# A change to a kernel

A Trainium2 kernel in raw Bass. Each change is traced through the code before it is run; then its result is given, and at the end why.

## The inputs

From the reference program:

~~~python
D_MODEL = 1024
BATCH = 1
SEQ = 512
DEPTH = 1
POOL_WINDOWS = (2, 4, 8, 16)
POOL_GROUPS = len(POOL_WINDOWS)
POOL_WIDTH = D_MODEL // 2
POOL_GW = POOL_WIDTH // POOL_GROUPS
N_HEADS = 16
HEAD_DIM = 64
N_KV_GROUPS = 2
HPG = N_HEADS // N_KV_GROUPS
NSA_WIDTH = N_HEADS * HEAD_DIM
KV_WIDTH = N_KV_GROUPS * HEAD_DIM
CMP_LEN = 32
CMP_STRIDE = 16
CMP_HIDDEN = 256
SEL_BLOCK = 64
N_SEL = 16
WINDOW = 512
Q_BLOCK = 64
SEL_BONUS = 1e4
NEG_INF = -1e30
ROPE_THETA = 10000.0
D_FF = 4 * D_MODEL
RMS_EPS = 1e-6
IN_SIZES = (POOL_WIDTH, NSA_WIDTH, KV_WIDTH, KV_WIDTH, KV_WIDTH, KV_WIDTH, KV_WIDTH, KV_WIDTH, 3 * N_HEADS, 2 * D_MODEL)
N_IN = sum(IN_SIZES)
IN_SPLITS = tuple(int(v) for v in np.cumsum(IN_SIZES)[:-1])
N_FOX_HEADS = 8
N_SB_HEADS = 8
FOX_WIDTH = N_FOX_HEADS * HEAD_DIM
SB_WIDTH = N_SB_HEADS * HEAD_DIM
N_GROUPS = 4
EXPERTS_PER_GROUP = 4
N_EXPERTS = N_GROUPS * EXPERTS_PER_GROUP
TOP_K_EXPERTS = 2
D_FF_EXPERT = D_MODEL // 2
Q_BLOCK_2 = 128
N_MOD = 6
def setup_inputs(seed=0):
    out = dict(first_inputs(seed))
    for name, value in second_inputs(seed + 1).items():
        if name != "x":
            out[name + "_2"] = value
    return out
def setup_inputs(seed=0):
    import zlib
    import numpy as np
    out = dict(_drawn_inputs(seed))
    spreads = {}
    factors = {'pe_k': 8.0,
     'pe_v': 2.815,
     'ada_b_2': 3.143,
     'norm1_g_2': 8.0,
     'b_forget_2': 8.0,
     'norm2_g_2': 4.841,
     'router_group_b_2': 64.0,
     'router_expert_b_2': 8.0,
     'final_g_2': 7.649}
    for name, (base, spread) in spreads.items():
        noise = np.random.default_rng([zlib.crc32(name.encode()), seed]).standard_normal(out[name].shape)
        drawn = base * np.exp(spread * noise) if base else spread * noise
        out[name] = jnp.asarray(drawn.astype(out[name].dtype))
    for name, factor in factors.items():
        out[name] = (out[name] * factor).astype(out[name].dtype)
    return out
~~~

## The kernel

This version passes the check below. Parts that the changes do not touch are left out, as marked.

~~~python
from contextlib import ExitStack
import numpy as np
import concourse.bass as bass
from concourse import mybir
F32 = mybir.dt.float32
F32R = mybir.dt.float32r
BF16 = mybir.dt.bfloat16
I32 = mybir.dt.int32
U32 = mybir.dt.uint32
ALU = mybir.AluOpType
ACT = mybir.ActivationFunctionType
AX = mybir.AxisListType.X
S = 512
# ... lines 14 to 16 left out
NRAW = 5
# ... lines 18 to 27 left out
VG_MIX, VG_MLP, VG_FIN, V_PS, VG1, VG2, V_C, V_BF = 0, 8, 16, 24, 28, 36, 44, 52
# ... lines 29 to 31 left out
    def up(self, *keys):
        self.n += self.step
        for k in keys:
            self.at[k] = self.n
        return self.sem, self.step
# ... lines 37 to 53 left out
class Psum:
# ... lines 55 to 58 left out
        self.ring, self.last = {}, [None] * 8
    def take(self, key, banks):
        self.ring[banks] = self.ring.get(banks, 0) + 1
        i = banks[self.ring[banks] % len(banks)]
        self.bank[key], self.prev[key] = i, self.last[i]
        self.last[i] = key
        return self.aps[i]
    def __getitem__(self, key):
        return self.aps[self.bank[key]]
def flat(a):
    return a.rearrange("p a b -> p (a b)")
def hif(ap):
    return ap.bitcast(F32)
def make_plan(t):
    plan = []
    def whole(name, kind="split"):
        plan.extend((name, u, kind) for u in range(t[name].shape[0]))
# ... lines 76 to 90 left out
    ada = 0
# ... lines 92 to 117 left out
def build_program(nc, t, ctx):
# ... lines 119 to 127 left out
    RAW = sb("RAW", [128, NRAW, 1024])
    X = sb("X", [128, 8, S])
    M = sb("M", [128, 8, S])
    PB = sb("PB", [128, 2, 1280])
    TB = sb("TB", [128, 3, 1280])
    PC = sb("PC", [128, 4, S])
    TAB = sb("TAB", [128, 2, S])
    VV = sb("VV", [128, 2, S])
    TMP = sb("TMP", [128, 4, S])
    identf = sb("identf", [128, 128])
    rotT = sb("rotT", [128, 128])
    onesf = sb("onesf", [128, 128])
# ... lines 140 to 147 left out
    vecs = sb("vecs", [128, 64])
    modt = sb("modt", [128, 48])
    gsc = sb("gsc", [128, 32])
    small = sb("small", [128, 64])
# ... lines 152 to 162 left out
    ps = Psum([ctx.enter_context(nc.psum_tensor(f"ps{i}", [128, 512], F32))[:, :] for i in range(8)])
    P = mark("pe_done")
    HI = mark("act_weights_hi")
    A = mark("act_done")
    LOV = mark("dve_weights_lo")
    V = mark("dve_done")
    LOP = mark("pool_weights_lo")
    G = mark("pool_done")
# ... lines 171 to 177 stand in the diff
    YS = [mark(f"unit_rows_stored{i}", 16) for i in range(2)]
    XE = [mark(f"extra_rows_landed{i}", 16) for i in range(2)]
    YE = [mark(f"extra_rows_stored{i}", 16) for i in range(2)]
    GAT = [mark(f"token_rows_landed{i}", 16) for i in range(4)]
    OUT = mark("out_stored", 16)
    EXTRA = mark("extra_units_over")
    plan, moe0, always = make_plan(t)
    IDX = {(name, u): n for n, (name, u, _) in enumerate(plan)}
    raws = [RAW[:, i, :] for i in range(NRAW)] + [RAW2[:, i, :] for i in range(8)]
    raws += [flat(M[:, 2 * j:2 * j + 2, :]) for j in range(4)] + [flat(PC[:, 2:4, :]), TB[:, 2, 0:1024]]
    NWIDE = NRAW + 14
    wide = [NWIDE - 1, NWIDE - 2] + list(range(NRAW, NRAW + 8)) + [(moe0 + i) % NRAW for i in range(NRAW)]
    wide += list(range(NRAW + 8, NWIDE - 2))
    LANDED = [mark(f"raw_landed{i}", 16) for i in range(NWIDE)]
    slot, raw_prev, held = {}, {}, {}
    spl, spl_prev, sheld, lo_by = {}, {}, {}, {}
    for n, (name, u, kind) in enumerate(plan):
        r = slot[n] = n % NRAW if n < moe0 else wide[(n - moe0) % NWIDE]
        raw_prev[n], held[r] = held.get(r), n
        if kind == "split":
# ... lines 198 to 202 left out
    LOADS, SPLITS = [[] for _ in plan], [[] for _ in plan]
    nl, nsp = 2, 2
    for n in range(len(plan)):
        end = always if n < always else len(plan)
# ... lines 207 to 210 left out
        while nsp <= min(n + NSPL - 1, end - 1):
            if plan[nsp][2] == "split":
# ... lines 213 to 218 left out
    def hi_half(act, n):
        act.wait_ge(*LANDED[slot[n]](n))
        if spl_prev[n] is not None:
            act.wait_ge(*P(("fed", spl_prev[n])))
        act.activation(RS[:, spl[n], 0, :], raws[slot[n]], ACT.Copy).then_inc(*HI.up(n))
    def lo_half(eng, n, mark):
        s = spl[n]
        eng.wait_ge(*HI(n))
        eng.tensor_tensor(RS[:, s, 1, :], raws[slot[n]], hif(RS[:, s, 0, :]), ALU.subtract).then_inc(*mark.up(n))
    def splits_act(act, n):
        for i in SPLITS[n]:
            hi_half(act, i)
    def splits_dve(dve, n):
        for i in SPLITS[n]:
            if lo_by[i] == "dve":
                lo_half(dve, i, LOV)
# ... lines 235 to 239 left out
    NR = small[:, 32:56]
    SQ2 = PB[:, 0, 0:512]
    Kz = M[:, :, :].rearrange("p (b g r) n -> p b g r n", b=2, g=2)
# ... lines 243 to 251 left out
    SCW = [PB[:, 1, 0:512], PB[:, 1, 512:1024]]
    gts = GTS.rearrange("p (i h b) -> p i h b", i=4, b=3)
    mcb = MCB.rearrange("p (i n) -> p i n", i=4)
# ... lines 255 to 261 stand in the diff
    VA = [VV[:, 0, :], VV[:, 1, :], TAB[:, 0, :], TAB[:, 1, :]]
    FB = [TMP[:, 0, :], TMP[:, 1, :]]
    ABT = TMP[:, :, :].rearrange("p a n -> p (a n)")[:, 0:1280]
    RW, RK, IO = flat(VBK[:, :, :])[:, 0:160], flat(KCZ[:, :, :])[:, 0:64], flat(VBK[:, :, :])[:, 160:288]
    G2, GF, G2B = flat(TAB[:, :, :]), flat(VV[:, :, :]), flat(TMP[:, 2:4, :])
# ... lines 267 to 273 left out
    GU = [PC[:, 0, :], PC[:, 1, :]]
    OB = [[flat(PC[:, 0:2, :]), flat(PC[:, 2:4, :])], [flat(TMP[:, 0:2, :]), flat(TMP[:, 2:4, :])],
          [PB[:, 0, 0:1024], PB[:, 1, 0:1024]], [TB[:, 0, 0:1024], TB[:, 1, 0:1024]]]
    GM_VECS = lambda base, k: vecs[:, base + k:base + k + 1]
    FIN = {i: [QKV[i - 1]] if i > 5 else [QKV[3], QKV[4]] if i == 5 else [QKV[i - 2]] for i in range(2, 15)}
    RB = (0, 1, 2, 3, 4, 5, 6)
# ... lines 280 to 288 left out
    def extra_units(eng, own, body):
# ... lines 290 to 292 left out
        before = [m.n for m in own]
# ... lines 294 to 297 left out
        with eng.Else():
            eng.nop()
            for m, n in zip(own, before):
                if m.n > n:
                    eng.sem_inc(m.sem, m.n - n)
    def tensor(pe):
        ps.restart()
        def take(key, banks=ALL8):
            b = ps.take(key, banks)
            if ps.prev[key] is not None:
                pe.wait_ge(*freed(ps.prev[key]))
            return b
        def dense(name, u, R, k0, K, ready=None, banks=ALL8):
# ... lines 311 to 313 left out
            for m in range(8 // K):
# ... lines 315 to 327 left out
                if m == 8 // K - 1:
                    last.then_inc(*P.up(key, ("fed", n)))
                else:
                    last.then_inc(*P.up(key))
        def dense_rows(name, R, banks, ready=None):
            for u in range(4):
# ... lines 334 to 336 left out
                for kk in range(2):
                    k = 2 * u + kk
                    wh, wl = (RS[:, s, x, kk * 512:kk * 512 + 512] for x in (0, 1))
                    for i in range(4):
# ... lines 341 to 347 left out
                        if k == 7 and i == 3:
                            last.then_inc(*P.up((name, i), ("fed", n)))
                        elif k == 7:
                            last.then_inc(*P.up((name, i)))
                        elif kk == 1 and i == 3:
                            last.then_inc(*P.up(("fed", n)))
# ... lines 354 to 357 left out
        def row_sums(key, acc, banks=ALL8):
# ... lines 359 to 362 left out
        def spread(key, j, banks=ALL8):
            b = take(key, banks)
            pe.wait_ge(*V(("dg", key)))
            pe.matmul(b[:, :], onesf[:, :], TMP[:, j, :], start=True, stop=True).then_inc(*P.up(key))
# ... lines 367 to 390 left out
        def compress_in():
            for kv in range(2):
                b = take(("ch", kv), B67)
                pe.wait_ge(*V(("cmp", kv)))
                for c in range(4):
                    n = IDX["w_c", kv * 4 + c]
                    pe.wait_ge(*LANDED[slot[n]](n))
# ... lines 398 to 401 left out
                    last.then_inc(*P.up(("fed", n), ("ch", kv)))
# ... lines 403 to 443 left out
        for i, u in enumerate(QKV):
            dense("w_qkv", u, RH, 0, 8, (lambda k: V(("h", k))) if i == 0 else None, RB6)
            if i == 1:
                pe.wait_ge(*LD["onesf"](0))
# ... lines 448 to 450 left out
                pe.wait_ge(*LD["identf"](0))
# ... lines 452 to 464 left out
        def attend(tag, N, head, needs, values, start, odd_bank):
# ... lines 466 to 481 left out
            for n in range(N + 3):
# ... lines 483 to 497 left out
                if 1 <= n <= N:
                    m = n - 1
                    for j in (0, 1, 3, 2):
# ... lines 501 to 503 left out
                        for ii in range(j, 4):
                            if j == 0:
                                pe.wait_ge(*V((tag + "pt", m, ii)))
                            last = pe.transpose(ps.aps[bi][:, o + 128 * (ii - j):o + 128 * (ii - j) + 128],
                                                PB[:, m % 2, OFF[ii] + 128 * j:OFF[ii] + 128 * j + 128],
                                                identf[:, :])
                        if j != 1:
                            last.then_inc(*P.up((tag + "tp", m, bi)))
        def nsa_start(m):
            if m % 4 == 0:
                pr = m // 4
                b = take(("o", pr), (7,))
                pe.wait_ge(*V("vbk"))
                pe.wait_ge(*A(("ev", ("cb", pr // 2))))
                pe.matmul(b[:, :], VBK[:, 2 * (pr // 4) + pr % 2, :], PC[:, pr // 2, :], start=True, stop=False,
                          skip_group_check=True)
# ... lines 520 to 532 left out
        def second_u(u):
            b = take(("yp", u))
            pe.wait_ge(*V(("uc", u)))
            pe.matmul(b[:, :], WP[:, 128 * u:128 * u + 128], UC, start=True, stop=True).then_inc(*P.up(("yp", u)))
        for m in range(8):
            if m >= 4:
                dense("w_u", m - 4, RH, 0, 8)
                if m == 4:
                    pe.wait_ge(*LD["wp"](0))
# ... lines 542 to 547 left out
        second_u(3)
        for m in range(8):
            dense("w_ga", m, RH, 0, 8)
            if m % 2 == 1:
# ... lines 552 to 573 stand in the diff
                if f == m == 0:
# ... lines 575 to 589 stand in the diff
        row_sums(("rms", 4), SQ2)
        spread(("rmsb", 4), 3)
        spread(("rmsb", 3), 2)
        for u in range(4):
# ... lines 594 to 598 left out
        def fox_start(m):
            if m % 2 == 0:
                take(("fo", m // 2), (7,))
# ... lines 602 to 604 left out
        attend("f", 8, lambda n: (QA[:, n // 2, :], M[:, n, :]),
# ... lines 606 to 612 left out
        def sb_scores(n):
            bs = [take(("z", n, x), (sets[n % 2][x],)) for x in range(3)]
            if n == 0:
                pe.wait_ge(*A(("ev", ("w2_kb", 3))))
            for j in (0, 1, 3, 2):
                x, o = SBP[j]
                w = 512 - 128 * j
                last = pe.matmul(bs[x][:, o:o + w], KB[:, n // 2, 128 * j:128 * j + 128], M[:, n, 128 * j:512],
                                 start=(o == 0), stop=False, skip_group_check=True)
            last.then_inc(*P.up(("z", n)))
        def sb_suffix(m):
            SPt = PB[:, m % 2, :]
            pe.wait_ge(*G(("mk", m)))
            for j in (0, 1, 3, 2):
# ... lines 627 to 629 left out
                pe.matmul(b[:, o:o + w], ntri[:, :], SPt[:, PACK[j]:PACK[j] + w], start=False, stop=False,
                          skip_group_check=True)
# ... lines 632 to 634 left out
                last = pe.matmul(b[:, o:o + 128], identb[:, :], maskt[:, :], start=False, stop=True,
                                 skip_group_check=True)
                if j != 1:
                    last.then_inc(*P.up(("su", m, x)))
        def sb_values(n):
            b = take(("so", n // 2), (6, 7))
            for j in range(4):
                for m in (n - 3, n - 2):
# ... lines 643 to 647 left out
                    last = pe.matmul(b[r0:r0 + 64, 128 * j:512], VA[j][:, 64 * m:64 * m + 64],
                                     TB[:, m % 3, PACK[j]:PACK[j] + 512 - 128 * j], start=(j == 0), stop=False,
                                     skip_group_check=True)
# ... lines 651 to 675 left out
        pe.wait_ge(*LD["rw"](0))
# ... lines 677 to 694 left out
        for ii in range(4):
            last = pe.matmul(b[:, 64:80], onesb[:, :], MB[:, 16 * ii:16 * ii + 16], start=False, stop=(ii == 3),
                             skip_group_check=True)
# ... lines 698 to 715 left out
        def up(u, name, bi):
            d = XH[u % 2]
            b = take((name, u), (bi,))
            for c in range(4):
                n = IDX[name, (u, c)]
                s = spl[n]
                pe.wait_ge(*HI(n))
                for kk in range(2):
                    k = 2 * c + kk
                    if k in (0, 4) and name == "w_gate":
                        pe.wait_ge(*V(("xh", u, k // 4)))
                    xh, xlo = (d[:, x, k // 4, 128 * (k % 4):128 * (k % 4) + 128] for x in (0, 1))
                    wh, wl = (RS[:, s, x, 512 * kk:512 * kk + 512] for x in (0, 1))
                    pe.matmul(b[:, :], xh, wh, start=(k == 0), stop=False)
                    pe.matmul(b[:, :], xlo, wh, start=False, stop=False)
                    if kk == 0:
                        pe.wait_ge(*lo(n))
                    last = pe.matmul(b[:, :], xh, wl, start=False, stop=(k == 7))
                last.then_inc(*P.up(("fed", n), (name, u)))
        def down(u):
# ... lines 736 to 738 left out
            for c in range(4):
# ... lines 740 to 752 left out
                last.then_inc(*P.up(("fed", n), ("dn", u, 1)))
# ... lines 754 to 774 left out
    def scalar(act):
# ... lines 776 to 780 left out
        def root(key, col, src=None):
            act.wait_ge(*P(key))
            act.activation(NR[:, col:col + 4], ps[key][:, 0:4], ACT.Sqrt, bias=small[:, 0:1], scale=1.0 / D).then_inc(
                *A.up(("ev", key)))
        act.dma_start(vecs[:, :], t["vecs"]).then_inc(*LD["vecs"].up(0))
        act.wait_ge(*LD["vecs"](0))
# ... lines 787 to 799 left out
        def cmp_front(Q):
            W = SCW[Q % 2]
            if Q == 0:
                act.wait_ge(*P(("fed", IDX["w_c", 7])))
# ... lines 804 to 882 left out
        act.dma_start(WP, t["w_pool"]).then_inc(*LD["wp"].up(0))
        act.dma_start(ICT, t["ict"]).then_inc(*LD["ict"].up(0))
# ... lines 885 to 887 left out
        def scaled_y(u):
            evict(("yp", u), PC[:, u, :], scale=GM_VECS(V_PS, u))
        for m in range(8):
            if m >= 4:
                splits_act(act, IDX["w_u", m - 4])
                if m > 4:
                    scaled_y(m - 5)
            splits_act(act, IDX["w_gb", m])
            sigmoid("w_gb", m)
            if m % 2 == 1:
                splits_act(act, IDX["w_nsa", m - 1])
                splits_act(act, IDX["w_nsa", m])
        scaled_y(3)
        act.wait_ge(*P(("fed", IDX["w_nsa", 7])))
        for u in range(4):
            act.wait_ge(*A(("ev", ("yp", u))))
            act.activation(RA[:, 0, u, :], PC[:, u, :], ACT.Copy).then_inc(*A.up(("yh", u)))
        def merged_hi(k, tag):
            act.wait_ge(*G((tag + "sum", k)))
            act.activation(RH[:, 0, k, :], M[:, k, :], ACT.Copy).then_inc(*A.up((tag, k)))
        for m in range(8):
            splits_act(act, IDX["w_ga", m])
            sigmoid("w_ga", m)
            if m == 7:
                act.wait_ge(*P(("fed", IDX["w_ga", 7])))
                for k in range(6):
                    merged_hi(k, "mg")
            if m % 2 == 1:
                splits_act(act, IDX["w_pp", m // 2])
        for k in (6, 7):
            merged_hi(k, "mg")
        for m in range(8):
            splits_act(act, IDX["w_out", m])
            act.wait_ge(*V(("ev", ("w_out", m))))
            if m == 0:
                square("sq2a", 0, RST)
                act.wait_ge(*P(("fed", IDX["w_pp", 3])))
            else:
                if m >= 3:
                    act.wait_ge(*(V(("sq2", m - 2)) if m - 2 == 7 else G(("sq2", m - 2))))
                elif m == 1:
# ... lines 929 to 945 stand in the diff
                if f == m == 0:
                    root(("rms", 2), 0)
                    evict(("rmsb", 2), RST)
                i = m % 2
                act.wait_ge(*P(("w_ff1", 8 * f + m)))
                if f == 0 and m < 2:
                    act.wait_ge(*V(("sq2", 7)))
                else:
                    act.wait_ge(*V(("ev", ("w_ff1", 8 * f + m - 2))))
                act.activation(TMP[:, i, :], ps["w_ff1", 8 * f + m], ACT.Relu).then_inc(*A.up(("relu", 8 * f + m)))
                act.wait_ge(*V(("ff", 8 * f + m)))
# ... lines 957 to 969 stand in the diff
                    act.wait_ge(*V(("ev", ("w_ff2", 24 + m))))
                    if m == 0:
                        act.wait_ge(*V(("ff", 31)))
# ... lines 973 to 986 stand in the diff
        for k in range(8):
            act.wait_ge(*V(("h2w", k)))
            act.activation(RH[:, 0, k, :], TMP[:, k % 4, :], ACT.Identity, bias=modt[:, k:k + 1]).then_inc(
                *A.up(("h2", k)))
        def fin_z(name, u, scale, free):
            act.wait_ge(*P((name, u)))
            if free is not None:
                act.wait_ge(*free)
# ... lines 995 to 1000 stand in the diff
        splits_act(act, IDX["w2_fa", 0])
        act.wait_ge(*V(("h2", 7)))
        evict(("w2_fa", 0), TMP[0:8, 0, :], ACT.Identity, slice(0, 8), bias=vecs[0:8, V_BF:V_BF + 1], also=["fy"])
# ... lines 1004 to 1008 left out
        act.activation(TMP[0:8, 1, :], TMP[0:8, 1, :], ACT.Ln, bias=small[0:8, 1:2]).then_inc(*A.up("fln"))
        act.wait_ge(*V("fscan"))
        act.dma_start(t["nf"], TMP[0:8, 3, :]).then_inc(*LD["nf"].up(0))
        for u in range(4):
            splits_act(act, IDX["w2_ka", u])
            fin_z("w2_ka", u, 1.0, V("kz2") if u == 0 else None)
        for u in range(4):
            splits_act(act, IDX["w2_va", u])
# ... lines 1017 to 1022 left out
        for u in range(4):
            splits_act(act, IDX["w2_qb", u])
            fin_z("w2_qb", u, 0.125, P(("fpv", 7)) if u == 0 else None)
        for u in range(4):
            splits_act(act, IDX["w2_kb", u])
            evict(("w2_kb", u), KB[:, u, :])
        def sb_logs(n):
# ... lines 1030 to 1039 left out
            act.activation(ABT, ABT, ACT.Ln, bias=small[:, 1:2]).then_inc(*A.up(("absln", n)))
# ... lines 1041 to 1061 left out
        def gate(name, m):
# ... lines 1063 to 1065 left out
            elif m >= 4:
                act.wait_ge(*G(("mg2sum", m - 4)))
            elif m == 0:
# ... lines 1069 to 1071 left out
        for m in range(0, 8, 2):
            for name in ("w2_ga", "w2_gb"):
                for mm in (m, m + 1):
                    splits_act(act, IDX[name, mm])
                    gate(name, mm)
                if name == "w2_ga":
                    splits_act(act, IDX["w2_fox", m // 2])
                else:
                    if m == 6:
                        act.wait_ge(*P(("fed", IDX["w2_gb", 7])))
                        for k in range(6):
                            merged_hi(k, "mg2")
                    splits_act(act, IDX["w2_sb", m // 2])
        act.dma_start(RW, t["rw"]).then_inc(*LD["rw"].up(0))
        act.dma_start(RK, t["rk"]).then_inc(*LD["rk"].up(0))
        act.dma_start(IO, t["io"]).then_inc(*LD["io"].up(0))
        for k in (6, 7):
            merged_hi(k, "mg2")
        one_row = lambda a: a.rearrange("(o n) -> o n", o=1).broadcast_to([128, 1024])
        for m in range(8):
            splits_act(act, IDX["w2_out", m])
# ... lines 1093 to 1095 left out
            else:
                if m >= 3:
                    act.wait_ge(*G(("sq5", m - 2)))
                elif m == 1:
                    act.wait_ge(*G(("mg2sum", 7)))
# ... lines 1101 to 1107 stand in the diff
        for k in range(8):
            act.wait_ge(*V(("htw", k)))
            act.activation(M[:, k, :], M[:, k, :], ACT.Identity, bias=modt[:, 24 + k:25 + k]).then_inc(*A.up(("ht", k)))
        evict("logits", TMP[0:20, 0, :], ACT.Identity, slice(0, 20), bias=vecs[0:20, V_BF + 1:V_BF + 2])
# ... lines 1112 to 1117 left out
        def load_x(u):
# ... lines 1119 to 1121 left out
            elif u < 16 or u >= 18:
# ... lines 1123 to 1133 left out
        def tiles(name, u):
            for c in range(4):
                splits_act(act, IDX[name, (u, c)])
# ... lines 1137 to 1165 left out
        act.activation(small[:, 24:25], small[:, 1:2], ACT.Sqrt).then_inc(*A.up("root0"))
        def normed(i):
            act.wait_ge(*V(("q3", i)))
            act.activation(OB[i][0], OB[i][0], ACT.Copy, scale=small[:, 16 + i:17 + i]).then_inc(*A.up(("q4", i)))
        for i in range(4):
            act.wait_ge(*V(("y2", i)))
            act.activation(OB[i][1], OB[i][0], ACT.Square, accum_out=small[:, 16 + i:17 + i]).then_inc(*A.up(("q1", i)))
# ... lines 1173 to 1177 left out
    def vector(dve):
        def tt(out, a, b, op, *keys):
            dve.tensor_tensor(out, a, b, op).then_inc(*V.up(*keys))
        def after(*keys):
            for k in keys:
                dve.wait_ge(*V(k))
# ... lines 1184 to 1190 left out
        dve.memset(small[:, 0:1], EPS).then_inc(*V.up("eps"))
        dve.memset(small[:, 1:2], 1.0).then_inc(*V.up("const"))
# ... lines 1193 to 1226 left out
        def blocks(u):
# ... lines 1228 to 1241 left out
            for lp in range(16):
                o = FP[kv][:, lp * 62:lp * 62 + 62].rearrange("p (g n) -> p g n", g=2)
                dve.tensor_scalar(o, F2[:, :, 2 * lp:2 * lp + 481:16], PE2[:, kv * 16 + lp:kv * 16 + lp + 1], None,
                                  ALU.add).then_inc(*V.up(("cmp", kv)))
# ... lines 1246 to 1265 left out
        def compress_out():
            for kv in range(2):
# ... lines 1268 to 1275 left out
                if kv == 0:
                    dve.wait_ge(*P(("ck", 0)))
                    dve.tensor_copy(T0, ps["ck", 0][:, 0:62]).then_inc(*V.up(("ev", ("ck", 0))))
                    dve.wait_ge(*LD["ctb"](0))
# ... lines 1280 to 1327 left out
        for i, u in enumerate(QKV):
# ... lines 1329 to 1335 left out
            elif i == 1:
                row_root(("rms", 1))
                dve.wait_ge(*LD["identf"](0))
                after(("rr", ("rms", 1)))
                diagonal(("rmsb", 1), 0, 3)
                for h in range(2):
                    dve.memset(M[:, 4 * h:4 * h + 4, :], 0.0).then_inc(*V.up("kzero"))
# ... lines 1343 to 1415 left out
        def pooled(u):
# ... lines 1417 to 1429 left out
            if u == 0:
                dve.wait_ge(*LD["ict"](0))
# ... lines 1432 to 1435 left out
        for m in range(8):
# ... lines 1437 to 1439 left out
            splits_dve(dve, IDX["w_gb", m])
            scaled_gate("w_gb", m)
            if m % 2 == 1:
                for mm in (m - 1, m):
                    splits_dve(dve, IDX["w_nsa", mm])
                    merge_first(("w_nsa", mm), "w_gb", mm, "mg")
        for u in range(4):
            dve.wait_ge(*A(("yh", u)))
            tt(RA[:, 1, u, :], PC[:, u, :], hif(RA[:, 0, u, :]), ALU.subtract, ("ya", u))
        def merged_lo(k, tag):
            if k % 2 == 0:
                dve.wait_ge(*A((tag, k)))
                tt(RH[:, 1, k, :], M[:, k, :], hif(RH[:, 0, k, :]), ALU.subtract, (tag, k))
        for m in range(8):
            splits_dve(dve, IDX["w_ga", m])
# ... lines 1455 to 1458 left out
            if m % 2 == 1:
                splits_dve(dve, IDX["w_pp", m // 2])
# ... lines 1461 to 1464 left out
        def residual(name, u, m):
            dve.wait_ge(*P((name, u)))
            tt(X[:, m, :], X[:, m, :], ps[name, u], ALU.add, ("ev", (name, u)))
        def last_square(tag, prev):
            dve.wait_ge(*A((tag + "a", 7)))
            dve.wait_ge(*prev)
            tt(RST, RST, TMP[:, 1, :], ALU.add, (tag, 7))
        for m in range(8):
            splits_dve(dve, IDX["w_out", m])
# ... lines 1474 to 1477 left out
                last_square("sq2", G(("sq2", 6)))
            dve.wait_ge(*A(("ha", m)))
            dve.scalar_tensor_tensor(RA[:, 1, m, :], X[:, m, :], GM_VECS(VG_MLP, m), hif(RA[:, 0, m, :]), ALU.mult,
# ... lines 1481 to 1496 stand in the diff
                i = m % 2
                splits_dve(dve, IDX["w_ff1", x])
                if x == 0:
# ... lines 1500 to 1507 left out
                tt(TMP[:, 2 + i, :], TMP[:, i, :], ps["w_ff1", x], ALU.mult, ("ev", ("w_ff1", x)))
                after(("ev", ("w_ff1", x)))
                tt(TMP[:, 2 + i, :], TMP[:, 2 + i, :], RST, ALU.mult, ("ff", x))
                if i == 0:
# ... lines 1512 to 1521 stand in the diff
                dve.scalar_tensor_tensor(gsc[:, 8:16], modt[:, 32:40], small[:, 1:2], vecs[:, VG2:VG2 + 8], ALU.add,
                                         ALU.mult).then_inc(*V.up("g2s"))
                after("g1s")
                tt(gsc[:, 16:24], gsc[:, 0:8], vecs[:, VG_FIN:VG_FIN + 8], ALU.mult, "ggs")
            for m in range(8):
                splits_dve(dve, IDX["w_ff2", 8 * f + m])
                residual("w_ff2", 8 * f + m, m)
                if f == 3 and m == 7:
                    last_square("sq3", G(("sq3", 6)))
                if f == 3 and m:
                    dve.wait_ge(*A(("sq4a", m)))
                    if m > 1:
# ... lines 1534 to 1540 stand in the diff
        after(("rr", ("rms", 3)))
        tt(NR[:, 4:8], NR[:, 0:4], NR[:, 0:4], ALU.mult, "n2a")
        after("n2a")
        dve.wait_ge(*P(("rms", 4)))
# ... lines 1545 to 1552 left out
        for k in range(8):
            j = k % 4
            if k == 0:
                dve.wait_ge(*P(("rmsb", 4)))
                after("ggs")
            elif k == 2:
                dve.wait_ge(*P(("rmsb", 3)))
            elif k >= 4:
                dve.wait_ge(*A(("h2", k - 4)))
            dve.scalar_tensor_tensor(TMP[:, j, :], X[:, k, :], gsc[:, 16 + k:17 + k], ps["rmsb", 4], ALU.mult,
                                     ALU.mult).then_inc(*V.up(("h2w", k), ("ev", ("rmsb", 4))))
            dve.wait_ge(*A(("h2", k)))
            dve.scalar_tensor_tensor(RH[:, 1, k, :], TMP[:, j, :], modt[:, k:k + 1], hif(RH[:, 0, k, :]), ALU.add,
                                     ALU.subtract).then_inc(*V.up(("h2", k)))
        for k in range(8):
            dve.scalar_tensor_tensor(X[:, k, :], X[:, k, :], GM_VECS(VG_FIN, k), ps["rmsb", 3], ALU.mult,
                                     ALU.mult).then_inc(*V.up(("x2", k), ("ev", ("rmsb", 3))))
        for u in range(4):
            splits_dve(dve, IDX["w2_qa", u])
        splits_dve(dve, IDX["w2_fa", 0])
# ... lines 1573 to 1576 left out
        tt(TMP[0:8, 2, :], TMP[0:8, 0, :], TMP[0:8, 1, :], ALU.add, "fsp")
# ... lines 1578 to 1580 left out
        dve.tensor_tensor_scan(TMP[0:8, 3, :], TMP[0:8, 2, :], TMP[0:8, 0, :], 0.0, ALU.add, ALU.add).then_inc(
# ... lines 1582 to 1591 left out
                dve.tensor_copy(VA[i], ps[name, i]).then_inc(*V.up(("ev", (name, i))))
# ... lines 1593 to 1601 left out
        def sb_softplus(n):
# ... lines 1603 to 1605 left out
            for x, o, w in SEGS:
                dve.scalar_tensor_tensor(PB[:, n % 2, o:o + w], ps["z", n, x][:, 0:w], 0.0, ABT[:, o:o + w], ALU.max,
                                         ALU.add).then_inc(*V.up(("sps", n)))
# ... lines 1609 to 1631 left out
        for m in range(8):
            splits_dve(dve, IDX["w2_out", m])
            dve.wait_ge(*P(("w2_out", m)))
            dve.scalar_tensor_tensor(X[:, m, :], ps["w2_out", m], modt[:, 16 + m:17 + m], X[:, m, :], ALU.mult,
                                     ALU.add).then_inc(*V.up(("ev", ("w2_out", m))))
            if m == 7:
                last_square("sq5", G(("sq5", 6)))
        dve.wait_ge(*LD["g2r"](0))
        dve.wait_ge(*LD["g2b"](0))
# ... lines 1641 to 1695 left out
        dve.wait_ge(*LD["rk"](0))
# ... lines 1697 to 1719 left out
        dve.tensor_tensor_scan(xi, xe, xa, 0.0, ALU.add, ALU.add).then_inc(*chain())
# ... lines 1721 to 1733 left out
        dve.wait_ge(*LD["io"](0))
# ... lines 1735 to 1809 left out
        dve.wait_ge(*LD["gfb"](0))
        for i in range(4):
            A_, B_ = OB[i]
            dve.wait_ge(*GAT[i](1))
            for hf in range(2):
                h = slice(512 * hf, 512 * hf + 512)
                dve.wait_ge(*P(("xr", i, hf)))
                dve.scalar_tensor_tensor(A_[:, h], A_[:, h], WK[:, 0, i:i + 1], ps["xr", i, hf], ALU.mult,
                                         ALU.add).then_inc(*V.up(("y1", i)))
            after(("y1", i))
            dve.scalar_tensor_tensor(A_, B_, WK[:, 1, i:i + 1], A_, ALU.mult, ALU.add).then_inc(*V.up(("y2", i)))
# ... lines 1821 to 1823 left out
    def gpsimd(pool):
        def tt(out, a, b, op, *keys):
            pool.tensor_tensor(out, a, b, op).then_inc(*G.up(*keys))
# ... lines 1827 to 1959 left out
        pool.wait_ge(*LD["gfb"](0))
# ... lines 1961 to 1963 left out
    def sync(sp):
        def late(n):
            name, (u, c), _ = plan[n]
            j = u - 16
            if j not in unit_of:
                unit_of[j] = sp.value_load(EXI[0:1, j:j + 1], min_val=0, max_val=15)
            return t[name][bass.ds(unit_of[j], 1), c, :, :].rearrange("a p n -> (a p) n")
        def load(n):
            name, u, _ = plan[n]
            r, before = slot[n], raw_prev[n]
            if before is None and r >= NRAW:
                if r < NRAW + 8:
                    sp.wait_ge(*P(("w2_sb", 7)))
                elif r < NRAW + 12:
                    sp.wait_ge(*P(("hr", 3, 1)))
# ... lines 1979 to 1984 stand in the diff
                sp.wait_ge(*lo(before))
            if n >= always:
                src = late(n)
            elif n >= moe0:
# ... lines 1989 to 1991 left out
            sp.dma_start(raws[r], src).then_inc(*LANDED[r].up(n))
# ... lines 1993 to 1996 left out
        def const(name, dst):
            sp.dma_start(dst, t[name]).then_inc(*LD[name].up(0))
        unit_of = {}
        for i in range(4):
            sp.dma_start(X[:, 2 * i:2 * i + 2, :], t["xT"][:, 2 * i:2 * i + 2, :]).then_inc(*XL[i].up(0))
            if i < 2:
                load(i)
        for name, dst in (("onesf", onesf), ("identf", identf), ("rotT", rotT)):
            const(name, dst[:, :])
        const("tab", TAB[:, :, :])
        for name, dst in (("ntri", ntri[:, :]), ("nones", nones[:, :]), ("sltm", sltm[:, :]),
                          ("maskb", PC[:, 2, 0:128]), ("maskt", PC[:, 2, 128:256]), ("pe2", PE2[:, :]), ("mcb", MCB),
                          ("cw2", CW2), ("ctb", CTB)):
            const(name, dst)
        first_ff, first_sb = IDX["w_ff1", 0], IDX["w2_qb", 0]
        for n in range(first_ff):
            loads(plan[n][:2])
        zeroed = 0
        for n in range(first_ff, first_sb):
            loads(plan[n][:2])
            if plan[n][0] == "w_ff1" and zeroed < 2 * NUNIT - 16:
                if zeroed == 0:
                    sp.wait_ge(*V("zeros"))
                u = zeroed
                dst = t["xs"][128 * u:128 * u + 128, :] if u < NUNIT else t["ys"][128 * (u - 7):128 * (u - 7) + 128, :]
                sp.dma_start(dst, ZEROS).then_inc(*ZERO.up("all"))
                zeroed += 1
        def forget_row(n):
            if n >= 2:
                sp.wait_ge(*V(("fmx", n - 2, 0)))
            sp.dma_start(FB[n % 2], t["nf"][n:n + 1, :].broadcast_to([128, 512])).then_inc(*LD[f"fb{n % 2}"].up(n))
        sp.wait_ge(*LD["nf"](0))
# ... lines 2029 to 2034 left out
        def extra():
            for n in range(always, len(plan)):
                loads(plan[n][:2])
            for i in range(2):
                sp.wait_ge(*XE[i](max(u for u in range(16, NUNIT) if u % 2 == i)))
                sp.wait_ge(*YE[i](max(u for u in range(16, NUNIT) if u % 2 == i)))
            for m in LANDED:
                sp.wait_ge(m.sem, m.n)
        extra_units(sp, [], extra)
        sp.nop().then_inc(*EXTRA.up(0))
        for i in range(4):
            if i < 2:
                sp.wait_ge(*G(("q5", i)))
                sp.dma_start(t["out"][0, 128 * i:128 * i + 128, :], OB[i][1]).then_inc(*OUT.up("all"))
                continue
            for hf in range(2):
                h = slice(512 * hf, 512 * hf + 512)
                sp.wait_ge(*V(("o", i, hf)))
                sp.dma_start(t["out"][0, 128 * i:128 * i + 128, h], OB[i][1][:, h]).then_inc(*OUT.up("all"))
        sp.wait_ge(*OUT("all"))
# ... lines 2055 to 2079 left out
def constants():
# ... lines 2081 to 2106 left out
    c["ctb"] = np.concatenate([np.tile(co, (2, 2)), np.tile(si, (2, 2))], axis=1)
# ... lines 2108 to 2110 left out
    c["ict"] = np.tile(np.concatenate([1.0 / np.minimum(np.arange(16) + 1, w) for w in (2, 4, 8, 16)]).astype(f), (128, 1))
    rk = np.zeros((128, 64), f)
    rk[:, 0:16] = np.tile(np.array([4, 3, 2, 1], f), 4)
# ... lines 2114 to 2116 left out
    c["io"] = np.tile(np.arange(128, dtype=f), (128, 1))
    return c
def layout(i):
# ... lines 2120 to 2137 left out
    a["w_ff1"] = tiles(i["w_ff1"][0])
# ... lines 2139 to 2141 left out
    a["ada"] = np.ascontiguousarray(aw).reshape(48, 128, 1024)
    a["adab"] = cols(i["ada_b_2"][0], 48)
    a["g2b"] = np.asarray(i["ada_b_2"])[0, 5120:6144]
# ... lines 2145 to 2157 left out
    a["vecs"] = vec
    rw = np.concatenate([np.asarray(i["router_group_w_2"])[0], np.asarray(i["router_expert_w_2"])[0]], axis=1)
    a["rw"] = rw.reshape(8, 128, 20).transpose(1, 0, 2).reshape(128, 160)
# ... lines 2161 to 2167 left out
def build(nc, arrays):
    t = {}
    for name, a in arrays.items():
        t[name] = nc.dram_tensor(f"in_{name}", a.shape, mybir.dt.from_np(a.dtype), kind="ExternalInput").ap()
# ... lines 2172 to 2178 stand in the diff
    import concourse.bacc as bacc
    from concourse.bass_utils import run_bass_kernel_spmd
    nc = bacc.Bacc("TRN2", target_bir_lowering=False, num_devices=1)
    arrays = layout(inputs)
# ... lines 2183 to 2185 left out
~~~

## The check

Each version is built for the chip and then run in the instruction-level simulator with its race detector on. The run must end, and the outputs must be finite and agree with the reference within bounds. A version can fail by a data race, a semaphore race, a deadlock, NaN or inf, wrong values, a read of memory that it has not written, or a refusal by the build. The simulator fills memory that was never written with NaN and refuses most reads of bytes that still belong to an earlier tile.

## Change 1, to the kernel above

~~~diff
--- before.py
+++ after.py
@@ -171,7 +171,7 @@
     XL = [mark(f"x_landed{i}", 16) for i in range(4)]
     LD = {n: mark(f"landed_{n}", 16) for n in (
         "vecs", "onesf", "identf", "rotT", "tab", "ntri", "nones", "sltm", "maskb", "maskt", "pe2", "mcb", "cw2",
-        "ctb", "wp", "ict", "mod", "modt", "adab", "nf", "fb0", "fb1", "rw", "rk", "io", "g2r", "g2b", "gfb")}
+        "ctb", "wp", "ict", "mod", "adab", "nf", "fb0", "fb1", "rw", "rk", "io", "g2r", "g2b", "gfb")}
     ZERO = mark("slots_zeroed", 16)
     SCAT = mark("rows_scattered", 16)
     XS = [mark(f"unit_rows_landed{i}", 16) for i in range(2)]
@@ -255,7 +255,8 @@
     UU, UA, UB, UC = PB[:, 0, 0:512], PB[:, 0, 512:1024], PB[:, 1, 0:512], PB[:, 1, 512:1024]
     WP, ICT = TB[:, 0, 0:512], TB[:, 1, 0:64]
     CA = small[:, 8:16]
-    MROW = PC[:, 0:3, :]
+    ACC = [flat(M[:, 2 * j:2 * j + 2, :]) for j in range(4)] + [flat(PC[:, 2 * j:2 * j + 2, :]) for j in range(2)]
+    G2ROW = PC[:, 0, :]
     ZEROS = TB[:, 2, 0:1024]
     ADB = RT[:, 512:560]
     QA = KB = PC
@@ -552,22 +553,18 @@
                 dense("w_pp", m // 2, RA, 0, 4, (lambda k: V(("ya", k))) if m == 1 else None)
         for m in range(8):
             dense("w_out", m, RH, 0, 8, (lambda k: V(("mg", k)) if k % 2 == 0 else G(("mg", k))) if m == 0 else None)
-        def ada_unit(u):
-            if u >= 48:
-                return
-            n = IDX["ada", u]
-            J, k, half = u // 16, (u % 16) // 2, u % 2
-            if u == 0:
-                pe.wait_ge(*V("ca"))
-            if u % 16 == 0:
-                take(("ada", J), (7,))
-            pe.wait_ge(*LANDED[slot[n]](n))
+        def modulation():
+            b = take("modt", (7,))
+            pe.wait_ge(*V(("ada", 47)))
+            for j in range(40):
+                last = pe.matmul(b[:, j:j + 1], ACC[j // 8][:, 128 * (j % 8):128 * (j % 8) + 128], onesf[:, 0:1],
+                                 start=True, stop=True)
+            last.then_inc(*P.up("modt"))
+            b = take("g2row", (7,))
             for c in range(2):
-                cc = 2 * half + c
-                last = pe.matmul(ps["ada", J][32 * cc:32 * cc + 1, :], CA[:, k:k + 1],
-                                 raws[slot[n]][:, 512 * c:512 * c + 512], start=(k == 0), stop=(k == 7),
-                                 skip_group_check=True)
-            last.then_inc(*P.up(("fed", n), ("ada", J)))
+                last = pe.matmul(b[32 * c:32 * c + 1, :], onesf[:, 0:1], ACC[5][:, 512 * c:512 * c + 512], start=True,
+                                 stop=True, skip_group_check=True)
+            last.then_inc(*P.up("g2row"))
         for f in range(4):
             for m in range(8):
                 dense("w_ff1", 8 * f + m, RA, 0, 8, (lambda k: V(("ha", k))) if f == m == 0 else None, RB)
@@ -575,15 +572,11 @@
                     pe.wait_ge(*V(("sq2", 7)))
                     row_sums(("rms", 2), RST, RB)
                     spread(("rmsb", 2), 3, RB)
-                ada_unit(16 * f + m)
-            if f == 3:
-                b = take("modt", RB)
-                pe.wait_ge(*LD["modt"](0))
-                pe.transpose(b[:, 0:48], TMP[0:48, 0, 0:128], identf[0:48, 0:48]).then_inc(*P.up("modt"))
+                if f == 3 and m == 1:
+                    modulation()
             for m in range(8):
                 dense("w_ff2", 8 * f + m, RH, 0, 8,
                       (lambda k: V(("ft", 8 * f + k)) if k % 2 == 0 else G(("ft", 8 * f + k))) if m == 0 else None, RB)
-                ada_unit(16 * f + 8 + m)
         pe.wait_ge(*V(("sq3", 7)))
         row_sums(("rms", 3), RST)
         pe.wait_ge(*V(("sq4", 7)))
@@ -929,17 +922,8 @@
                     act.wait_ge(*G(("mgsum", 7)))
                 square("sq2a", m, TMP[:, m % 2, :])
             act.activation(RA[:, 0, m, :], X[:, m, :], ACT.Copy, scale=GM_VECS(VG_MLP, m)).then_inc(*A.up(("ha", m)))
+        act.dma_start(ADB, t["adab"]).then_inc(*LD["adab"].up(0))
         act.activation(CA, vecs[:, V_C:V_C + 8], ACT.Sigmoid).then_inc(*A.up("ca"))
-        def mod_rows(J):
-            for cc in range(4):
-                act.wait_ge(*V(("mrow", J, cc)))
-                act.dma_start(t["mod"][4 * J + cc:4 * J + cc + 1, :], MROW[32 * cc:32 * cc + 1, J, :]).then_inc(
-                    *LD["mod"].up((J, cc)))
-        def ada_unit(u):
-            if u < 48:
-                splits_act(act, IDX["ada", u])
-                if u % 16 == 15:
-                    mod_rows(u // 16)
         for f in range(4):
             for m in range(8):
                 splits_act(act, IDX["w_ff1", 8 * f + m])
@@ -957,13 +941,12 @@
                 if m == 0:
                     act.wait_ge(*P(("fed", IDX["w_ff2", 8 * f - 1] if f else IDX["w_out", 7])))
                 act.activation(RH[:, 0, m, :], TMP[:, 2 + i, :], ACT.Copy).then_inc(*A.up(("fh", 8 * f + m)))
-                ada_unit(16 * f + m)
+                if 16 * f + m < 48:
+                    splits_act(act, IDX["ada", 16 * f + m])
             if f == 3:
-                act.wait_ge(*LD["mod"]((2, 3)))
-                act.wait_ge(*V(("ev", ("w_ff1", 30))))
-                act.dma_start(TMP[0:48, 0, 0:128], t["mod"].rearrange("a b -> (a b)").rearrange("(m p) -> m p", p=128)
-                              ).then_inc(*LD["modt"].up(0))
-                act.dma_start(ADB, t["adab"]).then_inc(*LD["adab"].up(0))
+                for c in range(2):
+                    act.wait_ge(*V(("g2row", c)))
+                    act.dma_start(t["mod"][c:c + 1, :], G2ROW[32 * c:32 * c + 1, :]).then_inc(*LD["mod"].up(c))
             for m in range(8):
                 splits_act(act, IDX["w_ff2", 8 * f + m])
                 if f == 3:
@@ -973,14 +956,13 @@
                         square("sq3a", 0, RST)
                         square("sq4a", 0, SQ2, scale=GM_VECS(VG_FIN, 0))
                     else:
-                        if m == 2:
-                            act.wait_ge(*P("modt"))
-                        elif m >= 3:
+                        if m >= 3:
                             act.wait_ge(*V(("sq4", m - 2)))
                         square("sq3a", m, TMP[:, m % 2, :])
                         act.wait_ge(*(V(("sq3", 7)) if m == 7 else G(("sq3", m))))
                         square("sq4a", m, TMP[:, m % 2, :], scale=GM_VECS(VG_FIN, m))
-                ada_unit(16 * f + 8 + m)
+                if 16 * f + 8 + m < 48:
+                    splits_act(act, IDX["ada", 16 * f + 8 + m])
         root(("rms", 3), 0)
         act.wait_ge(*V("n2m"))
         act.activation(NR[:, 4:8], NR[:, 4:8], ACT.Sqrt, bias=small[:, 0:1], scale=1.0 / D).then_inc(*A.up("n2r"))
@@ -995,6 +977,7 @@
             act.activation(M[0:64, 2 * u, :], ps[name, u][0:64, :], ACT.Copy, scale=scale).then_inc(*A.up((name, u)))
             act.activation(M[64:128, 2 * u + 1, :], ps[name, u][64:128, :], ACT.Copy, scale=scale).then_inc(
                 *A.up(("ev", (name, u))))
+        act.wait_ge(*LD["mod"](1))
         for u in range(4):
             splits_act(act, IDX["w2_qa", u])
             evict(("w2_qa", u), QA[:, u, :], scale=0.125)
@@ -1101,7 +1084,7 @@
                 square("sq5a", m, TMP[:, m % 2, :])
             if m == 2:
                 act.wait_ge(*P(("so", 4)))
-                act.dma_start(G2, one_row(t["mod"][10:12, :].rearrange("a b -> (a b)"))).then_inc(*LD["g2r"].up(0))
+                act.dma_start(G2, one_row(t["mod"].rearrange("a b -> (a b)"))).then_inc(*LD["g2r"].up(0))
                 act.dma_start(G2B, one_row(t["g2b"])).then_inc(*LD["g2b"].up(0))
                 act.dma_start(GF, one_row(t["final_g"])).then_inc(*LD["gfb"].up(0))
         root(("rms", 5), 0)
@@ -1481,16 +1464,22 @@
                                      ALU.subtract).then_inc(*V.up(("ha", m)))
         dve.wait_ge(*A("ca"))
         tt(CA, CA, vecs[:, V_C:V_C + 8], ALU.mult, "ca")
+        after("ca")
         dve.memset(ZEROS, 0.0).then_inc(*V.up("zeros"))
         def ada_unit(u):
-            if u < 48:
-                splits_dve(dve, IDX["ada", u])
-                if u % 16 == 15:
-                    J = u // 16
-                    dve.wait_ge(*P(("fed", IDX["ada", u])))
-                    for cc in range(4):
-                        dve.tensor_copy(MROW[32 * cc:32 * cc + 1, J, :], ps["ada", J][32 * cc:32 * cc + 1, :]).then_inc(
-                            *V.up(("mrow", J, cc), ("ev", ("ada", J))))
+            if u >= 48:
+                return
+            n = IDX["ada", u]
+            splits_dve(dve, n)
+            J, k, half = u // 16, (u % 16) // 2, u % 2
+            acc = ACC[2 * J + half]
+            dve.wait_ge(*LANDED[slot[n]](n))
+            if k == 0:
+                dve.tensor_scalar(acc, raws[slot[n]], CA[:, 0:1], None, ALU.mult).then_inc(*V.up(("ada", u)))
+                return
+            after(("ada", u - 2))
+            dve.scalar_tensor_tensor(acc, raws[slot[n]], CA[:, k:k + 1], acc, ALU.mult, ALU.add).then_inc(
+                *V.up(("ada", u)))
         for f in range(4):
             for m in range(8):
                 x = 8 * f + m
@@ -1512,10 +1501,15 @@
                     dve.wait_ge(*A(("fh", x)))
                     tt(RH[:, 1, m, :], TMP[:, 2, :], hif(RH[:, 0, m, :]), ALU.subtract, ("ft", x))
                 ada_unit(16 * f + m)
+                if x == 25:
+                    dve.wait_ge(*P("g2row"))
+                    for c in range(2):
+                        dve.tensor_copy(G2ROW[32 * c:32 * c + 1, :], ps["g2row"][32 * c:32 * c + 1, :]).then_inc(
+                            *V.up(("g2row", c), ("ev", "g2row")))
             if f == 3:
                 dve.wait_ge(*LD["adab"](0))
                 dve.wait_ge(*P("modt"))
-                tt(modt[:, :], ps["modt"][:, 0:48], ADB, ALU.add, ("ev", "modt"))
+                tt(modt[:, 0:40], ps["modt"][:, 0:40], ADB[:, 0:40], ALU.add, ("ev", "modt"))
                 after(("ev", "modt"))
                 dve.scalar_tensor_tensor(gsc[:, 0:8], modt[:, 8:16], small[:, 1:2], vecs[:, VG1:VG1 + 8], ALU.add,
                                          ALU.mult).then_inc(*V.up("g1s"))
@@ -1534,7 +1528,7 @@
                         after(("sq4", m - 1))
                     tt(SQ2, SQ2, TMP[:, m % 2, :], ALU.add, ("sq4", m))
                 ada_unit(16 * f + 8 + m)
-                if f == 0 and m == 1:
+                if f == 3 and m == 1:
                     for h in range(2):
                         dve.memset(M[:, 4 * h:4 * h + 4, :], 0.0).then_inc(*V.up("kz2"))
         row_root(("rms", 3))
@@ -1979,6 +1973,8 @@
                 else:
                     sp.wait_ge(*A(("sh", 4)))
                     sp.wait_ge(*V(("ev", ("so", 4))))
+            elif before is not None and plan[before][0] == "ada":
+                sp.wait_ge(*V(("ada", plan[before][1])))
             elif before is not None and plan[before][2] == "raw":
                 sp.wait_ge(*P(("fed", before)))
             elif before is not None:
@@ -2172,7 +2168,7 @@
     t["out"] = nc.dram_tensor("out_0", (1, S, D), F32, kind="ExternalOutput").ap()
     t["xs"] = nc.dram_tensor("xs", (NUNIT * 128, D), F32, kind="Internal").ap()
     t["ys"] = nc.dram_tensor("ys", (NUNIT * 128, D), F32, kind="Internal").ap()
-    t["mod"] = nc.dram_tensor("mod", (12, 512), F32, kind="Internal").ap()
+    t["mod"] = nc.dram_tensor("mod", (2, 512), F32, kind="Internal").ap()
     t["nf"] = nc.dram_tensor("nf", (8, 512), F32, kind="Internal").ap()
     program(nc, t)
 def kernel(**inputs):
~~~

### Trace

1. The diff, hunk by hunk.
- The `LD` list loses `"modt"`.
- `MROW` goes. `ACC` is six [128,1024] views: four over `M`, two over `PC`. `G2ROW` is `PC[:, 0, :]`.
- PE: `ada_unit` and the transpose go. `modulation()` makes 40 one-column matmuls into bank 7 under key `"modt"`, then two into bank 7 under key `"g2row"`. It is called at f=3, m=1 of the `w_ff1` loop.
- ScalarE: the `ADB` load moves to before the f loop. `mod_rows` and the `t["mod"]` to `TMP` load go. Two row stores from `G2ROW` appear after the f=3 `w_ff1` loop. The `P("modt")` wait at m=2 goes. `LD["mod"](1)` is waited on before `w2_qa`. The `G2` load reads the whole of `t["mod"]`.
- VectorE: `ada_unit` accumulates into `ACC`. At x == 25 it waits for `P("g2row")` and copies the two rows. `modt` is now 40 columns wide. The `kz2` memset moves from f=0 to f=3.
- SyncE: a slot last held by an `ada` unit is released by `V(("ada", u))`. `t["mod"]` becomes (2, 512).

2. Arithmetic of the accumulation. Unit u has J = u // 16, k = (u % 16) // 2, half = u % 2. u=0 gives ACC[0], k=0, a plain multiply. u=2 gives ACC[0], k=1. u=33 gives ACC[5], k=0. u=47 gives ACC[5], k=7. The old rows were 4J + 2·half + c, each 512 wide, so ACC[2J + half] holds columns 1024(2J + half) onward. Summing over partitions with `onesf[:, 0:1]` gives column j of `modt` as ACC[j // 8] columns 128(j % 8) to +128, 40 columns for chunks 0 to 4. Chunk 5 is columns 5120 to 6143, matching `g2b`. The values are as intended.

3. Is the read-modify-write of `acc` ordered on VectorE? `after(("ada", u - 2))` waits for the previous writer of the same view. For u=2 that is u=0. `after("ca")` covers the `CA` scalar, which matters because the Trainium skill's Vector engine page says the DRAIN does not make a same-engine read-after-write safe. This is ordered.

4. Is `M` free at u=0? ScalarE reads `M[:, k, :]` in `merged_hi`; the low halves feed keys `V(("mg", k))` and `G(("mg", k))`, on which the first `w_out` dense waits. VectorE's `residual("w_out", ...)` work then follows `P(("w_out", m))`, before u=0. Low halves follow high halves, since they subtract `RH[:, 0, k, :]`. The visible readers are behind VectorE's first write. For `PC`, chunk 4 begins at u=32 (f=2), after `w_pp` consumed both halves of `PC`'s y data. The printed readers are covered here too.

5. Slot reuse. Previously the PE read the raw slot and `P(("fed", before))` released it. Now VectorE is the reader, and the new branch in `load` precedes the `"raw"` branch, so `V(("ada", u))` is awaited before overwriting. VectorE itself waits on `LANDED[slot[n]](n)`. Both directions have a line.

6. The `modt` matmuls. Each has `start=True` and fills one column of bank 7. Clearing the bank's bits does not clear data, so earlier columns stay. Widths: stationary [128,128], moving [128,1], output [128,1], legal. `"g2row"` writes partitions 0 and 32, legal column starts, 512 fp32 each, one bank.

7. Now the bank handling inside `modulation()`. `take("modt", (7,))`: the ring counter over one bank always picks 7, and `self.prev["modt"]` is the last key of bank 7, from before `w_ff1` since `RB` is banks 0 to 6. Then `self.last[7] = "modt"`. Next `pe.wait_ge(*V(("ada", 47)))`. Which step produces unit 47? 16f + 8 + m with f=2, m=7, in the `w_ff2` loop of f=2. The call is at f=3, m=1, so VectorE reaches unit 47 without anything from `modulation()`. That wait can be met.

8. The second take: `b = take("g2row", (7,))`. Again i = 7, and `self.prev["g2row"] = self.last[7] = "modt"`. It is not None, so the wrapper `take` executes `pe.wait_ge(*freed(ps.prev[key]))`, which is `freed("modt")`. The body of `freed` is left out. Every eviction is recorded under `("ev", key)`, and the sole such record for this key is VectorE's `tt(modt[:, 0:40], ps["modt"][:, 0:40], ADB[:, 0:40], ALU.add, ("ev", "modt"))`. So the PE halts here until that add has finished.

9. Where does VectorE issue that add? Its order at f=3 is: x=24, x=25, then inside the m loop `if x == 25: dve.wait_ge(*P("g2row"))` and two copies, then x=26 to 31, then `if f == 3:` with the `modt` add. So the add lies after the wait for `P("g2row")`. `P("g2row")` is incremented by `last.then_inc(*P.up("g2row"))`, on the second of the matmuls following the second take.

10. Does something break the circle? PE: inc `modt`, wait for `("ev", "modt")`, g2row matmuls, inc `g2row`. VectorE: wait for `g2row`, copies, six more units, inc `("ev", "modt")`. Could a P count for `g2row` be met early by other PE increments? P is a cumulative counter incremented only by the PE in program order, and the PE is stopped before that increment. Could V reach the ev count early? V is likewise cumulative and its later value comes only after VectorE's halted wait. ScalarE and Pool have no printed increment of either mark. Does the PE's call come at the same iteration? `if f == 3 and m == 1` follows dense unit 25, and VectorE at x=25 needs only that unit's output, so both arrive. The circle closes on every schedule.

11. Remaining places, briefly. `kz2` memset of `M` at f=3 follows VectorE's `P("modt")` wait, so the PE's reads are past. The `G2ROW` copy overwrites part of ACC[4] after `P("g2row")`, which follows the `modt` matmuls in PE order. The row stores wait `V(("g2row", c))`. `LD["mod"](1)` equals 32, both stores complete, before `evict(("w2_qa", 0), ...)` writes `PC[:, 0, :]` and before `G2` reads `t["mod"]`. The removed `P("modt")` wait on ScalarE guarded a `TMP` read that no longer exists.

12. The earlier `ADB` load writes `RT[:, 512:560]` after the `w_out` loop. The former users of those columns are in omitted lines, so nothing can be settled about them; no printed line shows a clash.

13. Weighing. The accumulation, the slot release and the DRAM rows hold on the printed lines. The two takes of bank 7 make the PE wait for a VectorE add that stands behind VectorE's own wait for the second take's matmuls. This is certain on every schedule, at f=3, m=1. One omitted element is the body of `freed`, whose role is fixed by its use. The forecast is a deadlock between the PE and VectorE; a race over the unseen `RT` users is only a small alternative.

Verdict before the run: it deadlocks (chance of passing: 4 in 100).

### Result

The version deadlocked.

~~~text
DeadlockException: Deadlock detected!
simulate(): machine quiescent with 27 timeline(s) still parked — deadlock:
  core 0 I-12277: parked on SemWait { wait: SyncWait { sync_type: semaphore, id: 100, ant_name: Some("pe_done"), wait_mode: sem_ge_imm, wait_value: Some(398), wait_reg: None }, receive_overhead_ns: 4 }
  core 0 I-15638: parked on SemWait { wait: SyncWait { sync_type: semaphore, id: 100, ant_name: Some("pe_done"), wait_mode: sem_ge_imm, wait_value: Some(397), wait_reg: None }, receive_overhead_ns: 7 }
  core 0 I-17304: parked on SemWait { wait: SyncWait { sync_type: semaphore, id: 101, ant_name: Some("act_weights_hi"), wait_mode: sem_ge_imm, wait_value: Some(110), wait_reg: None }, receive_overhead_ns: 35 }
[cut]
~~~

## Trying a fix

Steps 8 to 10 found it. By take order, `pe_done` 397 is likely VectorE's wait for `g2row`, and 398 ScalarE's for `("w_ff1", 26)`. The PE's own wait is cut. The second bank-7 take is the faulty line; `g2row` needs a bank whose release precedes x == 25, and the `RB` ring supplies one.

~~~diff
--- before.py
+++ after.py
@@ -561,5 +561,5 @@
                                  start=True, stop=True)
             last.then_inc(*P.up("modt"))
-            b = take("g2row", (7,))
+            b = take("g2row", RB)
             for c in range(2):
                 last = pe.matmul(b[32 * c:32 * c + 1, :], onesf[:, 0:1], ACC[5][:, 512 * c:512 * c + 512], start=True,
~~~

The `RB` take reuses the bank of `("w_ff2", 19)`, seven takes back, which VectorE evicts before x == 24. `g2row` then no longer waits for the `modt` add, and bank 7 keeps `modt` untouched until that add. Later dense units shift by one bank, as they did with the old `modt` take. The main risk is a hidden race: the early `ADB` load against left-out users of `RT`, or `ACC` against left-out users of `M` and `PC`. Chance of passing: 82 in 100.

The patched version passed the check.

The run confirms that the deadlock is gone and that no race or wrong value shows; the patched version was not run on a chip. The patch cures the fault: `g2row` no longer waits for the `modt` add. It gives up one of the seven `RB` banks to `g2row` until VectorE's copies, and keeps the change whole. By the code, `take("modt", RB)` with `g2row` left in bank 7 would also serve (not run), since units 26 to 31 need only the other six banks.

## Why change 1 failed

The rule that decides the case is in the code: `take` waits for the release of a bank's last key, so that release must not stand behind a wait for what the PE signals only after the new take. Before the change, the only keys that took bank 7 in the `w_ff1` and `w_ff2` loops were `("ada", J)`, whose copies waited for `P(("fed", IDX["ada", u]))`, and `modt` had an `RB` bank; no release stood behind a later result. A chip would hang too (not run): the Trainium skill's page on debugging hangs lists unsatisfiable semaphore waits as a cause.

The trace in hindsight. The forecast was right; steps 8 to 10 decided it. One side remark in step 10 is false: "VectorE at x=25 needs only that unit's output". The product also reads `TMP[:, i, :]`, which ScalarE writes under `("relu", 25)`, and `RST` follows; that does not touch the circle. Step 1 says that `modt` is now 40 columns wide; the tensor stays [128, 48] and only the add narrows to 40 columns, which does not touch the circle either. Step 8's "Every eviction is recorded under `("ev", key)`" is false as a general statement: the reads of `ps["xr", i, hf]` are recorded under `("y1", i)`. For `modt` the record is `("ev", "modt")`, as the step says. Step 8 rested on the left-out body of `freed`, which the result bears out. Steps 4 and 12 left open unseen users of `M` and `RT[:, 512:560]`; the patched version keeps both accesses and the simulator found no race there, which settles nothing about the chip.

To carry over. When two successive takes fall on the same PSUM bank, check that the release of the first key does not stand, directly or through another engine, behind a wait for anything that the PE signals only after the second take.
